# A change to a kernel

A Trainium2 kernel in raw Bass. Each change is traced through the code before it is run; then its result is given, and at the end why.

## The inputs

From the reference program:

~~~python
D_MODEL = 1024
BATCH = 1
SEQ = 512
DEPTH = 2
N_A_LAYERS = DEPTH // 2
N_B_LAYERS = DEPTH - N_A_LAYERS
HEAD_DIM = 64
EPS = 1e-6
ROPE_THETA = 10000.0
MLSTM_HEADS = 4
MLSTM_DV = (3 * D_MODEL // 4) // MLSTM_HEADS
MLSTM_DQK = MLSTM_DV // 2
MLSTM_QK_W = MLSTM_HEADS * MLSTM_DQK
MLSTM_V_W = MLSTM_HEADS * MLSTM_DV
MLSTM_CHUNK = 64
GATE_SOFTCAP = 15.0
M_INIT = -1e30
SWA_Q_HEADS = (3 * D_MODEL // 4) // HEAD_DIM
SWA_KV_HEADS = 4
SWA_Q_W = SWA_Q_HEADS * HEAD_DIM
SWA_KV_W = SWA_KV_HEADS * HEAD_DIM
SWA_WINDOW = 128
MEM_TOKENS = 256
MEM_HEADS = 4
MEM_HEAD_DIM = (D_MODEL // 4) // MEM_HEADS
MEM_W = MEM_HEADS * MEM_HEAD_DIM
A_IN_W = 2 * MLSTM_QK_W + 2 * MLSTM_V_W + 2 * MLSTM_HEADS + MEM_W
B_IN_W = SWA_Q_W + MEM_W
MIX_W = MLSTM_V_W + MEM_W
D_FF = ((8 * D_MODEL // 3 + 255) // 256) * 256
CHUNK = 64
Q_BLOCK = 128
N_MIXERS = 2
HEAD_DIM_2 = 128
N_MEM = 256
MEM_WIDTH = MEM_HEADS * HEAD_DIM_2
MIX_WIDTH = 2 * D_MODEL
CONV_WIDTH = MIX_WIDTH - MEM_WIDTH
def setup_inputs(seed=0):
    out = dict(first_inputs(seed))
    for name, value in second_inputs(seed + 1).items():
        if name != "x":
            out[name + "_2"] = value
    return out
def setup_inputs(seed=0):
    import zlib
    import numpy as np
    out = dict(_drawn_inputs(seed))
    spreads = {}
    factors = {'sinks_b': 6.921,
     'mem_ln_g_2': 7.032,
     'mem_ln_b_2': 8.0,
     'a_conv_b_2': 8.0,
     'a_ln_g_2': 6.067,
     'a_ln_b_2': 8.0,
     'a_post_b_2': 3.908,
     'b_w_mkv_2': 4.938,
     'b_post_b_2': 5.681}
    for name, (base, spread) in spreads.items():
        noise = np.random.default_rng([zlib.crc32(name.encode()), seed]).standard_normal(out[name].shape)
        drawn = base * np.exp(spread * noise) if base else spread * noise
        out[name] = __import__('jax').numpy.asarray(drawn.astype(out[name].dtype))
    for name, factor in factors.items():
        out[name] = (out[name] * factor).astype(out[name].dtype)
    return out
~~~

## The kernel

This version passes the check below. Parts that the changes do not touch are left out, as marked.

~~~python
import math
import numpy as np
import concourse.bass as bass
from concourse import mybir
F32 = mybir.dt.float32
F32R = mybir.dt.float32r
I32 = mybir.dt.int32
ALU = mybir.AluOpType
AF = mybir.ActivationFunctionType
AX = mybir.AxisListType
P = 128
D = 1024
KB = D // P
SEQ = 512
NT = SEQ // P
MEMT = 2
MEM = MEMT * P
EPS = 1e-6
LN_EPS = 1e-5
NEG = -1e30
UNIT = 2048
# ... lines 22 to 31 stand in the diff
FB = DFF // P
CONVW, TAPS = 1536, 31
CB = CONVW // P
AH = 12
# ... lines 36 to 51 left out
K_ID, K_ONE = 0, 128
# ... lines 53 to 80 left out
A_SLOTS = [("a_glu", 0), ("a_glu", 1), ("a_glu", 2), ("a_glu", 10), ("a_glu", 3), ("a_mem_q", 0), ("a_glu", 4),
# ... lines 82 to 95 left out
U = {key: at for at, key in enumerate(ORDERED)}
# ... lines 97 to 107 left out
    def mark(self, *event, by=1):
        self.n += by
        if event:
            assert event not in self.table, event
            self.table[event] = self.name, self.n
        return self.sem, by
    def so_far(self):
        return self.name, self.n
# ... lines 116 to 118 left out
    def wait_ge(self, name, value):
        if value > self.covered.get(name, 0):
            self.covered[name] = value
            self.engine.wait_ge(self.tallies[name].sem, value)
# ... lines 123 to 125 left out
def staggered(count, delays):
    return [[(s, step - delays[s]) for s in reversed(range(len(delays))) if 0 <= step - delays[s] < count]
            for step in range(count + delays[-1])]
Y_ORDER = [*range(AH, MIXB), *range(AH)]
def build(nc, x_in, mem_in, mem2_in, pos_in, cols_in, rows_in, const_in, weights_in, out, known):
    pe, act, dve, pool, sp = nc.tensor, nc.scalar, nc.vector, nc.gpsimd, nc.sync
    events, banks_of, tallies = {}, {}, {}
# ... lines 133 to 135 left out
    def after(*event):
        return known["events"][event] if known else ("loaded", 1)
# ... lines 138 to 143 left out
    T, A, V, G = tally("group_full"), tally("act_done"), tally("dve_done"), tally("pool_done")
    PE, ACT, DVE, POOL, SP = (Waits(e, tallies) for e in (pe, act, dve, pool, sp))
    mem_park = nc.dram_tensor("mem_park", (2, P, 2048), F32, kind="Internal").ap()
    at = [16512]
    def place(name, shape, dtype=F32, offset=None):
        size = 4 * int(np.prod(shape[1:]))
        if offset is None:
            offset, at[0] = at[0], at[0] + (size + 31) // 32 * 32
        return nc.alloc_sbuf_tensor_at(name, shape, dtype, offset=offset)
# ... lines 153 to 155 left out
    row_b = place("row_b", [P, D])
    small = place("small", [P, 256])
    rotary = place("rotary", [P, 2, NT, 32])
    minus_half = small[:, 240:256]
# ... lines 160 to 162 left out
    small_rows = place("small_rows", [P, 32])
    x_res = place("x_res", [P, NT, D])
    x_base = at[0]
    XH = place("XH", [P, KB, SEQ], F32R)
    XL = place("XL", [P, KB, SEQ], F32R)
    RAW = [place(f"RAW{j}", [P, UNIT]) for j in range(2)]
    WH = [place(f"WH{j}", [P, UNIT], F32R) for j in range(2)]
    WL = [place(f"WL{j}", [P, UNIT], F32R) for j in range(2)]
    big = at[0]
    BIG = (229344 - big) // 32 * 32
# ... lines 173 to 180 stand in the diff
    squares_junk = [place(f"squares_junk{j}", [P, LV], offset=big + 95040 + 768 * j) for j in range(2)]
    angles = place("angles", [P, 384], offset=big + 32768)
# ... lines 183 to 189 left out
    mix_late = [place("mix_late", [P, 2, 512], offset=big + 2 * FB * SEQ * 4), row_b[:, :].rearrange("p (t d) -> p t d", t=2)]
    KVH = place("KVH", [P, KB, SEQ], F32R, offset=big + 16384)
    KVL = place("KVL", [P, KB, SEQ], F32R, offset=big + 61440)
    proj = place("proj", [P, NT, A_IN], offset=big)
# ... lines 194 to 202 left out
    mixed = place("mixed", [P, NT, D], offset=big + 61568)
    mqT = place("mqT", [P, 2, SEQ], offset=big + 77952)
# ... lines 205 to 209 left out
    Y = place("Y", [P, MIXB, SEQ], offset=big)
# ... lines 211 to 242 left out
    silu = [row_b[:, 0:512], row_b[:, 512:1024]]
    bank = [nc.alloc_psum_tensor(f"bank{b}", [P, SEQ], F32) for b in range(8)]
    ident = const[:, K_ID:K_ID + P]
    ones = const[:, K_ONE:K_ONE + P]
    def col(base, k):
        return cols[:, base + k:base + k + 1]
    def stat(kind, i):
# ... lines 250 to 256 stand in the diff
            PE.wait_ge(*after("emptied", *held[b]))
        held[b] = group
        banks_of[group] = b
        return bank[b]
    def bank_of(*group):
        return bank[known["banks"][group] if known else 0]
    split, lowered, lowered_pool = [0], [0], [U[A_SLOTS[2]]]
    def load_units_sp():
        for u in range(2, N_UNITS):
            SP.wait_ge("split_lo", u - 1)
# ... lines 267 to 269 left out
    def split_act():
        u, j = split[0], split[0] % 2
        if u >= N_UNITS:
            return
        split[0] += 1
        ACT.wait_ge(*unit_there(u))
        ACT.wait_ge("unit_used", u - 1)
        act.activation(WH[j][:, :], RAW[j][:, :], AF.Copy).then_inc(*hi.mark())
# ... lines 278 to 289 left out
    def split_quarter_act(q):
        u, j = split[0], split[0] % 2
        s = slice(q * UNIT // 4, (q + 1) * UNIT // 4)
        if q == 0:
            ACT.wait_ge(*unit_there(u))
            ACT.wait_ge("unit_used", u - 1)
        last = q == 3
        part = act.activation(WH[j][:, s], RAW[j][:, s], AF.Copy)
        part.then_inc(*(hi.mark() if last else A.mark("quarter", u, q)))
        split[0] += last
    def lower_quarter_dve(q):
        u, j = lowered[0], lowered[0] % 2
        s = slice(q * UNIT // 4, (q + 1) * UNIT // 4)
        last = q == 3
        if last:
            DVE.wait_ge("split_hi", u + 1)
        else:
            DVE.wait_ge(*after("quarter", u, q))
        part = dve.tensor_tensor(WL[j][:, s], RAW[j][:, s], WH[j][:, s].bitcast(F32), ALU.subtract)
        part.then_inc(*(lo.mark() if last else V.mark()))
        lowered[0] += last
    def three_passes(ps, ah, al, bh, bl, first, last):
        pe.matmul(ps, ah, bh, start=first, stop=False)
        pe.matmul(ps, ah, bl, start=False, stop=False)
        return pe.matmul(ps, al, bh, start=False, stop=last)
    FEATURE_STEPS = 18
    def feature_step_pe(k, u, n=SEQ, widths=(P, P), first=0, source=None, half=None,
                        ring="product"):
        xh, xl = source or (XH, XL)
        at = 0
        if half is not None:
            n, first, at = SEQ // 2, SEQ // 2 * half, SEQ // 2 * half
# ... lines 322 to 337 left out
    def chunk_tile_pe(u, group, t, k0, n, k_blocks, tokens, per_unit=4, first=0, ring="product", last=False):
        ks, j = range(k0, min(k0 + per_unit, k_blocks)), u % 2
        if k0 == 0:
            take_bank(ring, *group, t)
        ps = bank[banks_of[(*group, t)]]
        for kb in ks:
            th, tl, k = tokens(kb)
            tt = slice(first + t * P, first + (t + 1) * P)
            s = slice((kb - k0) * n, (kb - k0 + 1) * n)
            mm = three_passes(ps[:, 0:n], th[:, k, tt], tl[:, k, tt], WH[j][:, s], WL[j][:, s],
                              kb == 0, kb == k_blocks - 1)
        if ks[-1] == k_blocks - 1:
            mm.then_inc(*(used if last else T).mark("full", *group, t))
        elif last:
            mm.then_inc(*used.mark())
    def chunk_unit_pe(u, group, k0, n, k_blocks, tiles, tokens, per_unit=4, first=0, ready=None, ring="product"):
# ... lines 354 to 362 left out
    def from_x(kb):
# ... lines 364 to 368 left out
    def chunk_out_act(group, tiles, dst, sums=None, units=1):
# ... lines 370 to 393 left out
    def first_loads_pool():
# ... lines 395 to 398 left out
        pool.dma_start(small_rows[:, 0:2 * LH + SH],
                       rows_in[R_GATE:N_ROWS].rearrange("(a n) -> a n", a=1).partition_broadcast(P)
                       ).then_inc(*pooled.mark("small_rows", by=16))
    def load_row_pool(which, start, name, n=D):
        dst, there = {"a": (row_a, in_row_a), "b": (row_b, in_row_b)}[which]
        src = rows_in[start:start + n].rearrange("(a n) -> a n", a=1).partition_broadcast(P)
        pool.dma_start(dst[:, 0:n], src).then_inc(*there.mark("row", name, by=16))
    def root_pool(v, eps, name):
        pool.tensor_tensor(v, v, eps[:, 0:v.shape[-1]] if known else eps, ALU.add).then_inc(*G.mark())
        POOL.wait_ge(*G.so_far())
        pool.tensor_tensor(v, v, minus_half[:, 0:v.shape[-1]] if known else v, ALU.pow).then_inc(*G.mark("root", *name))
    def inverse_root_dve(v, eps, name):
        dve.tensor_scalar(v, v, eps, None, ALU.add).then_inc(*V.mark("spread", *name))
        DVE.wait_ge(*after("root", *name))
    def inverse_root_pool(v, name):
        POOL.wait_ge(*after("spread", *name))
# ... lines 415 to 437 stand in the diff
                              high[:, s[0], s[1]].bitcast(F32), ALU.subtract).then_inc(*V.mark("emptied", *name, t, half))
    def last_mix(t):
# ... lines 440 to 492 left out
    def tail_act(name, group, pre, high=None):
# ... lines 494 to 506 left out
    def tail_dve(name, group, mixes, row, parts=None):
# ... lines 508 to 535 left out
        for first in range(0, NT, 2):
# ... lines 537 to 557 left out
        for kb in range(KB):
# ... lines 559 to 563 left out
        for kb in range(KB):
# ... lines 565 to 568 left out
        for kb in range(KB):
# ... lines 570 to 573 left out
    def turn_memory2_pe():
        PE.wait_ge(*after("m2_scaled"))
        for pair in range(KB // 2):
            ps = take_bank("spare", "m2", pair)
            for q in range(2 * MEMT):
                half, t = divmod(q, MEMT)
# ... lines 580 to 585 left out
        for kb in range(KB):
# ... lines 587 to 591 left out
        for kb in range(KB):
# ... lines 593 to 616 left out
        for layer in range(2):
# ... lines 618 to 634 left out
        for layer in range(2):
# ... lines 636 to 660 left out
        for layer in range(2):
# ... lines 662 to 730 left out
    gates = scr[:, 0:32].rearrange("p (t g) -> p t g", g=8)
# ... lines 732 to 735 left out
    LAST = 5
    def in_a_unit_pe(i, b):
        chunk_unit_pe(U["in_a", 2 * i + b], ("in_a", i), 4 * b, A_CHUNK, KB, NT, from_x)
    def in_a_pe():
        PE.wait_ge("split_lo", U["in_a", 0] + 1)
        for t in range(NT):
# ... lines 742 to 757 stand in the diff
    def in_a_tile_act(i, t):
        ACT.wait_ge(*after("full", "in_a", i, t))
        act.activation(proj[:, t, i * A_CHUNK:(i + 1) * A_CHUNK], bank_of("in_a", i, t)[:, 0:A_CHUNK], AF.Copy).then_inc(
            *A.mark("emptied", "in_a", i, t))
    def in_a_act():
# ... lines 763 to 809 stand in the diff
        for t in range(NT):
            for s in range(t + 1):
                mm = pe.matmul(ps[:, t * 4:t * 4 + 4], const[:, K_TRI:K_TRI + P] if s == t else ones, nlf[:, s, :],
                               start=s == 0, stop=s == t)
        mm.then_inc(*T.mark("full", "log_sums"))
    def c_rows_pe():
        for h in range(LH):
            PE.wait_ge(*after("diag", h))
            ps = take_bank("spare", "c_row", h)
            pe.matmul(ps[:, :], ones, diag[:, h, :], start=True, stop=True).then_inc(*T.mark("full", "c_row", h))
    def lstm_gates_act():
        ACT.wait_ge(*after("gate_sum"))
        act.activation(gates, gates, AF.Tanh, scale=1.0 / SOFTCAP).then_inc(*A.mark())
        ACT.wait_ge(*A.so_far())
        act.activation(e_f, gates[:, :, 4:8], AF.Exp, scale=-SOFTCAP).then_inc(*A.mark())
        ACT.wait_ge(*A.so_far())
        act.activation(nlf, e_f, AF.Ln, bias=1.0).then_inc(*A.mark("log_forget"))
    def c_rows_act():
        for h in range(LH):
            ACT.wait_ge(*after("full", "c_row", h))
            act.activation(c_row[:, h, :], bank_of("c_row", h)[:, :], AF.Copy).then_inc(*A.mark("emptied", "c_row", h))
    def gate_sum_dve():
# ... lines 832 to 838 stand in the diff
        dve.tensor_copy(scr[:, 96:112], bank_of("log_sums")[:, 0:16]).then_inc(*V.mark("emptied", "log_sums"))
        DVE.wait_ge(*V.so_far())
        dve.scalar_tensor_tensor(out=cc, in0=gates[:, :, 0:4], scalar=SOFTCAP, in1=nb, op0=ALU.mult,
                                 op1=ALU.add).then_inc(*V.mark())
        DVE.wait_ge(*V.so_far())
        for h in range(LH):
            for t in range(NT):
                dve.tensor_scalar(diag[:, h, t * P:(t + 1) * P], ident, cc[:, t, h:h + 1], None, ALU.mult).then_inc(
# ... lines 847 to 859 stand in the diff
    def last_columns_pe(t, b, q):
        u, kb = U["in_a", 2 * LAST + b], 4 * b + q
        if kb == 0:
            PE.wait_ge("split_lo", u + 2)
            take_bank("beside", "in_a", LAST, t)
        s, tt = slice(q * A_CHUNK, (q + 1) * A_CHUNK), slice(t * P, (t + 1) * P)
        mm = three_passes(bank[banks_of["in_a", LAST, t]][:, 0:A_CHUNK], XH[:, kb, tt], XL[:, kb, tt], WH[u % 2][:, s],
                          WL[u % 2][:, s], kb == 0, kb == KB - 1)
        if kb == KB - 1:
# ... lines 869 to 917 stand in the diff
            mm = pe.transpose(ps[:, c * P:(c + 1) * P], S[:, c * P:(c + 1) * P], ident)
        mm.then_inc(*T.mark("full", "turn", *name))
    def turn_scores_act(name, dst, w):
        ACT.wait_ge(*after("full", "turn", *name))
# ... lines 922 to 932 stand in the diff
                if stage == 0:
# ... lines 934 to 969 stand in the diff
                    dve.tensor_scalar(stat(1, i), stat(0, i), -1.0, None, ALU.mult).then_inc(*V.mark("lstm_max", j))
                elif stage == 1:
                    DVE.wait_ge(*after("lstm_exp", j))
                    DVE.wait_ge(*after("full", "lstm", j))
                    if i >= 4:
                        DVE.wait_ge(*after("full", *turned(i - 4)[0]))
                    dve.tensor_tensor_reduce(S_of(i, w), bank_of("lstm", j)[:, 0:w], T_of(i, w), 1.0, 0.0, ALU.mult,
                                             ALU.add, stat(2, i)).then_inc(*V.mark("emptied", "lstm", j))
                    DVE.wait_ge(*V.so_far())
                    dve.scalar_tensor_tensor(out=stat(2, i), in0=stat(2, i), scalar=-1.0, in1=stat(2, i), op0=ALU.mult,
                                             op1=ALU.max).then_inc(*V.mark())
                    DVE.wait_ge(*V.so_far())
# ... lines 982 to 994 stand in the diff
        if stage == 0:
            r = slice(64 * (h % 2), 64 * (h % 2) + 64)
            ps = take_bank(ring, "mem", layer, k)
            pe.matmul(ps[:, 0:MEM], qb(h // 2)[r, t * P:(t + 1) * P], mem_kv1[layer][r, 0, h // 2, :], start=True,
                      stop=True).then_inc(*T.mark("full", "mem", layer, k))
        elif stage == 2:
            PE.wait_ge(*after("mem_recip", layer, k))
            turn_scores_pe(("mem", layer, k), S_of(i, MEM, layer), MEM, ring)
        elif stage == 3:
# ... lines 1004 to 1009 left out
    def memory_job_act(stage, i, k, layer, turned_before=()):
        if stage == 0:
            ACT.wait_ge(*after("mem_max", layer, k))
            if turned_before:
                ACT.wait_ge(*after("full", *turned_before))
            act.activation(S_of(i, MEM, layer), bank_of("mem", layer, k)[:, 0:MEM], AF.Exp, bias=stat(1, i), scale=HD ** -0.5,
                           accum_out=stat(2, i)).then_inc(*A.mark("emptied", "mem", layer, k))
        elif stage == 2:
            turn_scores_act(("mem", layer, k), T_of(i, MEM, layer), MEM)
    def memory_job_dve(stage, i, k, layer):
        t, h = MEM_JOBS[k]
        if stage == 0:
            DVE.wait_ge(*after("full", "mem", layer, k))
            dve.tensor_reduce(stat(0, i), bank_of("mem", layer, k)[:, 0:MEM], AX.X, ALU.max).then_inc(*V.mark())
            DVE.wait_ge(*V.so_far())
            dve.tensor_scalar(stat(1, i), stat(0, i), -HD ** -0.5, None, ALU.mult).then_inc(*V.mark("mem_max", layer, k))
        elif stage == 1:
            DVE.wait_ge(*after("emptied", "mem", layer, k))
            dve.reciprocal(stat(4, i), stat(2, i)).then_inc(*V.mark("mem_recip", layer, k))
        elif stage == 3:
            DVE.wait_ge(*after("full", "mem_out", layer, k))
            dve.tensor_scalar(mixed[:, t, 768 + h * 64:832 + h * 64], bank_of("mem_out", layer, k)[:, 0:64], stat(4, i),
                              None, ALU.mult).then_inc(*V.mark("emptied", "mem_out", layer, k))
    head_squares = small[:, 64:80]
    def head_square_act(j):
        t, h = divmod(j, LH)
        if j >= 2:
            ACT.wait_ge(*after("head_squared", j - 2))
        ACT.wait_ge(*after("emptied", "lstm_out", j))
# ... lines 1039 to 1062 stand in the diff
        POOL.wait_ge(*after("m1_squared"))
        load_row_pool("a", R_MIXPOST[0], "mix_post0")
        head_norm_pool()
    def turn_mixed_pe(layer, ready):
        for event in ready:
            PE.wait_ge(*after(*event))
        for kb in range(KB):
            ps = take_bank("spare", "mixed", layer, kb)
            for t in range(NT):
                mm = pe.transpose(ps[:, t * P:(t + 1) * P], mixed[:, t, kb * P:(kb + 1) * P], ident)
            mm.then_inc(*T.mark("full", "mixed", layer, kb))
    def turn_mixed_act(layer):
        for kb in range(KB):
            ACT.wait_ge(*after("full", "mixed", layer, kb))
            act.activation(XH[:, kb, :], bank_of("mixed", layer, kb)[:, :], AF.Copy).then_inc(*A.mark("high", "mixed", layer, kb))
    def turn_mixed_dve(layer):
        for kb in range(KB):
            DVE.wait_ge(*after("high", "mixed", layer, kb))
# ... lines 1081 to 1098 stand in the diff
        if layer:
            turn_mixed_act(layer)
        split_act()
        for t in range(NT):
            mix_squares_act(("out", layer, 0), 0, t, out_mix)
        split_act()
        tail_act(("n1", layer), ("out", layer, 1), True)
    def out_first_dve(layer):
# ... lines 1107 to 1109 left out
        DVE.wait_ge(*after("row", f"mix_post{layer}"))
# ... lines 1111 to 1114 left out
    def out_first_pool(layer, row_free):
        POOL.wait_ge(*after(*row_free))
        load_row_pool("b", R_FFNPRE[layer], f"ffn_pre{layer}")
        tail_pool(("n1", layer), True)
# ... lines 1119 to 1148 left out
            dve.tensor_tensor(silu[i % 2], silu[i % 2], bank_of(u, 1)[:, :], ALU.mult).then_inc(*V.mark("emptied", u, 1))
# ... lines 1150 to 1205 left out
    def turn_all_pe(name, src, blocks, ring="spare"):
# ... lines 1207 to 1216 left out
        for first in range(0, NT, 2):
# ... lines 1218 to 1234 left out
        for first in range(0, NT, 2):
# ... lines 1236 to 1250 left out
    def rotate_dve(buf, heads, group, first, name, tiles=range(NT), scratch=0):
# ... lines 1252 to 1281 left out
    for e, (layer, unit, k) in enumerate(BESIDE):
# ... lines 1283 to 1287 left out
    def beside(n, lag=0):
# ... lines 1289 to 1293 left out
        layer, unit, k = BESIDE[e]
# ... lines 1295 to 1315 left out
        layer, unit, k = BESIDE[e]
# ... lines 1317 to 1335 left out
        for layer in range(2):
# ... lines 1337 to 1340 left out
    def sliding_pe():
# ... lines 1342 to 1349 left out
        for n, step in enumerate(SLIDE_ORDER):
# ... lines 1351 to 1353 left out
            other = beside(n)
# ... lines 1355 to 1386 left out
        for n, step in enumerate(SLIDE_ORDER):
# ... lines 1388 to 1405 left out
        for n, step in enumerate(SLIDE_ORDER):
# ... lines 1407 to 1441 left out
        for step in range(count + 6):
# ... lines 1443 to 1447 left out
    def second_memory_job(layer, t, h, S_ring, T_ring, i):
        kv = kv2[layer]
        return dict(query=Y[:, AH + h, t * P:(t + 1) * P], keys=kv[:, h * MEM:(h + 1) * MEM], width=MEM,
                    value=lambda c: kv[:, 1024 + 512 * c + h * P:1024 + 512 * c + (h + 1) * P], S=S_ring[i % len(S_ring)],
                    T=T_ring[i % len(T_ring)], out=Y[:, AH + h, t * P:(t + 1) * P], bias=None, rings=(len(S_ring), len(T_ring)))
    def job_pe(stage, name, i, job, ring="spare"):
# ... lines 1454 to 1543 left out
    def back_pe(name, c, first=0):
# ... lines 1545 to 1552 left out
        for row in rows:
# ... lines 1554 to 1680 left out
    def conv_act():
        for s in range(1, SUM_SLOT):
            a_unit_act(s - 1)
            split_act()
            jobs, taps = jobs_in(s), apart_in(s)
# ... lines 1686 to 1703 left out
        for step, now in enumerate(staggered(CB, (0, 2, 3))):
# ... lines 1705 to 1722 left out
        dve.tensor_tensor(conv_in[c][:, PAD:PAD + SEQ], glu_buffer(c), bank_of(u, 0)[:, :], ALU.mult).then_inc(*V.mark("emptied", u, 0))
    def tap_dve(c, k):
        so_far, source = bank[4 + c % 2][:, :], conv_in[c][:, k:k + SEQ]
# ... lines 1726 to 1735 left out
    def a_slot_dve(s):
        key, taps, jobs = A_SLOTS[s - 1], taps_in(s), jobs_in(s)
# ... lines 1738 to 1779 left out
        for step, now in enumerate(staggered(CB, (0, 2, 3))):
# ... lines 1781 to 1798 left out
        for step in range(NT + 1):
# ... lines 1800 to 1830 left out
        ps = take_bank("spare", "values")
# ... lines 1832 to 1834 left out
        ps = take_bank("spare", "wi")
# ... lines 1836 to 1950 left out
    def sparse_jobs():
        jobs = []
# ... lines 1953 to 1968 left out
    def gate_b_pe():
        for event in (("sel", NT - 1), ("kv2", 1), ("emptied", U["b_mem_q", 1], 1)):
            PE.wait_ge(*after(*event))
        jobs = sparse_jobs()
# ... lines 1973 to 1981 left out
    def gate_b_act():
        ACT.wait_ge(*after("sel", NT - 1))
        jobs = sparse_jobs()
# ... lines 1985 to 1998 left out
    def gate_b_dve():
        jobs = sparse_jobs()
# ... lines 2001 to 2015 left out
        for step in staggered(MIXB, (0, 1)):
# ... lines 2017 to 2031 left out
        for step in staggered(MIXB, (0, 1)):
# ... lines 2033 to 2097 left out
        gate_b_dve()
        last_dve()
    def program_pool():
# ... lines 2101 to 2107 stand in the diff
        out_first_pool(1, ("normed", "n3", NT - 1))
        feed_forward_pool(1, False)
        conv_pool()
# ... lines 2111 to 2118 left out
def pack_weights(a):
# ... lines 2120 to 2126 left out
    def token_chunks(names, w, n, per_unit=4):
        r = rows_of(w)
        parts = [(c, k) for c in range(0, w.shape[1], n) for k in range(0, r.shape[1], per_unit)]
        for key, (c, k) in zip(names, parts, strict=True):
            put(key, r[:, k:k + per_unit, c:c + n])
# ... lines 2132 to 2140 left out
    def names(matrix, count, *layer):
        return [(matrix, *layer, i) for i in range(count)]
    def pairs_of(matrix):
        return [(matrix, c, i) for c in range(2) for i in range(4)]
    def memory_first(w):
        return np.concatenate([w[AH * P:], w[:AH * P]])
    def run(start, blocks):
        return [((start + 2 * P * i, P), (start + 2 * P * i + P, P)) for i in range(blocks // 2)]
    for layer in range(2):
        feature_blocks([("mem_kv", layer, 0)], a["w_mem_kv"][layer], run(0, 2))
        token_chunks([("mem_kv", layer, 1)], a["w_mem_kv"][layer][:, 256:], 256, per_unit=8)
    for layer, w in enumerate((a["a_w_mkv_2"][0], a["b_w_mkv_2"][0])):
# ... lines 2153 to 2159 stand in the diff
        token_chunks(names("out", 4, layer), a["w_out"][layer], 512)
        feature_blocks(names("ffn_in", FB, layer), a["w_ffn_in"][layer], [((j * P, P), (DFF + j * P, P)) for j in range(FB)])
        token_chunks(names("ffn_out", 12, layer), a["w_ffn_out"][layer], 512)
# ... lines 2163 to 2166 left out
    token_chunks(pairs_of("a_out"), memory_first(a["a_w_out_2"][0]), 512)
# ... lines 2168 to 2179 left out
    return np.stack([units[key] for key in ORDERED])
# ... lines 2181 to 2209 left out
~~~

## The check

Each version is built for the chip and then run in the instruction-level simulator with its race detector on. The run must end, and the outputs must be finite and agree with the reference within bounds. A version can fail by a data race, a semaphore race, a deadlock, NaN or inf, wrong values, a read of memory that it has not written, or a refusal by the build. The simulator fills memory that was never written with NaN and refuses most reads of bytes that still belong to an earlier tile.

## Change 1, to the kernel above

~~~diff
--- before.py
+++ after.py
@@ -22,10 +22,10 @@
 LH, LQK, LV = 4, 96, 192
 A_IN = 2 * LH * LQK + 2 * LH * LV + 2 * LH + 256
 A_CHUNK = A_IN // 6
-COL_QK = 2 * LH
-COL_MQ = COL_QK + 2 * LH * LQK
-COL_O = COL_MQ + 256
-COL_V = COL_O + LH * LV
+COL_O = 2 * LH
+COL_MQ = COL_O + LH * LV
+COL_QK = COL_MQ + 256
+COL_V = COL_QK + 2 * LH * LQK
 SOFTCAP = 15.0
 SH, SKV, HD = 12, 4, 64
 DFF = 2816
@@ -173,8 +173,9 @@
     assert BIG >= 2 * FB * SEQ * 4 + 4096, BIG
     S_buf = [place(f"S{j}", [P, SEQ], offset=x_base + 2048 * j) for j in range(4)]
     T_buf = [place(f"T{j}", [P, SEQ], offset=x_base + 8192 + 2048 * j) for j in range(4)]
-    S_lstm = [place(f"Sl{j}", [P, SEQ], offset=big + 4 * (j * A_IN + COL_QK)) for j in range(4)]
-    T_lstm = [place(f"Tl{j}", [P, SEQ], offset=big + 4 * (j * A_IN + COL_QK) + 2048) for j in range(4)]
+    S_lstm = [place(f"Sl{j}", [P, SEQ], offset=big + 4 * (j * A_IN + COL_MQ)) for j in range(4)]
+    T_lstm = [place(f"Tl{j}", [P, SEQ], offset=big + 4 * (j * A_IN + COL_MQ) + 2048)[:, :] for j in range(4)]
+    T_lstm += [row_b[:, 0:SEQ], row_b[:, SEQ:2 * SEQ]]
     c_row = place("c_row", [P, LH, SEQ], offset=big + 82048)
     diag = place("diag", [P, LH, SEQ], offset=big + 61568)
     scr = place("scr", [P, 176], offset=big + 94336)
@@ -250,7 +251,7 @@
         return small[:, 16 + 8 * kind + i % 8:17 + 8 * kind + i % 8]
     turn, held = {}, {}
     def take_bank(ring, *group):
-        first, count = {"product": (0, 4), "spare": (4, 4), "all": (0, 8), "beside": (0, 2), "six": (2, 6), "jobs": (6, 2), "sums": (7, 1)}[ring]
+        first, count = {"product": (0, 4), "spare": (4, 4), "all": (0, 8), "beside": (0, 2), "six": (2, 6), "five": (3, 5), "third": (2, 1), "fourth": (3, 1), "jobs": (6, 2), "sums": (7, 1)}[ring]
         b = first + turn.get(ring, 0) % count
         turn[ring] = turn.get(ring, 0) + 1
         if b in held:
@@ -415,23 +416,23 @@
         pool.tensor_tensor(v, v, minus_half[:, 0:v.shape[-1]] if known else v, ALU.pow).then_inc(*G.mark("root", *name))
     def normed_rows(name):
         return xn_first if name == ("n0",) else xn
-    def turn_tile_pe(name, src, t, ring="spare"):
-        for half in range(2):
+    def turn_tile_pe(name, src, t, ring="spare", halves=range(2)):
+        for half in halves:
             ps = take_bank(ring, *name, t, half)
             for q in range(4):
                 kb = 4 * half + q
                 mm = pe.transpose(ps[:, q * P:(q + 1) * P], src[:, t, kb * P:(kb + 1) * P], ident)
             mm.then_inc(*T.mark("full", *name, t, half))
-    def parts_of_tile_act(name, t, high=None):
+    def parts_of_tile_act(name, t, high=None, halves=range(2)):
         high = XH if high is None else high
-        for half in range(2):
+        for half in halves:
             ACT.wait_ge(*after("full", *name, t, half))
             act.activation(high[:, 4 * half:4 * half + 4, t * P:(t + 1) * P],
                            bank_of(*name, t, half)[:, :].rearrange("p (q n) -> p q n", q=4),
                            AF.Copy).then_inc(*A.mark("high", *name, t, half))
-    def parts_of_tile_dve(name, t, parts=None):
+    def parts_of_tile_dve(name, t, parts=None, halves=range(2)):
         high, low = parts or (XH, XL)
-        for half in range(2):
+        for half in halves:
             DVE.wait_ge(*after("high", *name, t, half))
             s = slice(4 * half, 4 * half + 4), slice(t * P, (t + 1) * P)
             dve.tensor_tensor(low[:, s[0], s[1]], bank_of(*name, t, half)[:, :].rearrange("p (q n) -> p q n", q=4),
@@ -742,16 +743,19 @@
             PE.wait_ge(*after("emptied", "n0", t, 1))
             chunk_tile_pe(U["in_a", 0], ("in_a", 0), t, 0, A_CHUNK, KB, from_x, last=t == NT - 1)
         in_a_unit_pe(0, 1)
-        for i in range(1, 3):
-            for b in range(2):
-                in_a_unit_pe(i, b)
+        in_a_unit_pe(1, 0)
+        in_a_unit_pe(1, 1)
         log_sums_pe()
+        in_a_unit_pe(2, 0)
+        in_a_unit_pe(2, 1)
         in_a_unit_pe(3, 0)
-        proj_turn_pe()
+        c_rows_pe()
         in_a_unit_pe(3, 1)
-        c_rows_pe()
-        for b in range(2):
-            in_a_unit_pe(4, b)
+        in_a_unit_pe(4, 0)
+        queries_turn_pe()
+        keys_turn_pe(range(2 * LH - 1))
+        in_a_unit_pe(4, 1)
+        keys_turn_pe([2 * LH - 1])
     def in_a_out_act(i):
         for t in range(NT):
             in_a_tile_act(i, t)
@@ -763,47 +767,68 @@
         for i in range(LAST):
             split_act()
             if i == 3:
-                proj_turn_act()
-            in_a_out_act(i)
-            split_act()
+                c_rows_act()
+            elif i == 4:
+                queries_turn_act()
+                keys_turn_act(range(2 * LH - 1))
+            for t in range(NT):
+                if (i, t) == (LAST - 1, NT - 1):
+                    split_act()
+                in_a_tile_act(i, t)
+            if i < LAST - 1:
+                split_act()
             if i == 0:
                 lstm_gates_act()
-            elif i == 3:
-                c_rows_act()
-        for t in range(NT):
-            o = proj[:, t, COL_O:COL_O + 768]
-            ACT.wait_ge(*after("emptied", "in_a", LAST - 1, t))
-            act.activation(o, o, AF.Sigmoid).then_inc(*A.mark("o_gate", t))
+            elif i == 1:
+                output_gate_act()
+        keys_turn_act([2 * LH - 1])
     def in_a_dve():
         for i in range(LAST):
             lower_dve()
-            if i == 3:
+            if i == 2:
                 lstm_sums_dve()
             lower_dve()
             if i == 0:
                 gate_sum_dve()
-    def proj_turn_pe():
+            elif i == 1:
+                output_gate_dve()
+    def output_gate_act():
+        for t in range(NT):
+            o = proj[:, t, COL_O:COL_O + LH * LV]
+            ACT.wait_ge(*after("emptied", "in_a", 1, t))
+            act.activation(o, o, AF.Sigmoid).then_inc(*A.mark("o_gate", t))
+    def output_gate_dve():
+        DVE.wait_ge(*after("row", "mlstm"))
+        for t in range(NT):
+            o = proj[:, t, COL_O:COL_O + LH * LV]
+            DVE.wait_ge(*after("o_gate", t))
+            dve.tensor_tensor(o, o, row_b[:, 0:LH * LV], ALU.mult).then_inc(*V.mark("head_factor", t))
+    def queries_turn_pe():
         for t in range(NT):
             PE.wait_ge(*after("emptied", "in_a", 2, t))
-        for h in range(2 * LH):
+        for c in range(2):
+            ps = take_bank("spare", "mq", c)
+            for t in range(NT):
+                mm = pe.transpose(ps[:, t * P:(t + 1) * P], proj[:, t, COL_MQ + c * P:COL_MQ + (c + 1) * P], ident)
+            mm.then_inc(*T.mark("full", "mq", c))
+    def queries_turn_act():
+        for c in range(2):
+            ACT.wait_ge(*after("full", "mq", c))
+            act.activation(mqT[:, c, :], bank_of("mq", c)[:, :], AF.Copy).then_inc(*A.mark("emptied", "mq", c))
+    def keys_turn_pe(heads):
+        for t in range(NT):
+            PE.wait_ge(*after("emptied", "in_a", 3 if heads[0] == 0 else 4, t))
+        for h in heads:
             ps = take_bank("spare", "qk", h)
             for t in range(NT):
                 at = COL_QK + h * LQK
                 mm = pe.transpose(ps[0:LQK, t * P:(t + 1) * P], proj[:, t, at:at + LQK], ident)
             mm.then_inc(*T.mark("full", "qk", h))
-        for c in range(2):
-            ps = take_bank("spare", "mq", c)
-            for t in range(NT):
-                mm = pe.transpose(ps[:, t * P:(t + 1) * P], proj[:, t, COL_MQ + c * P:COL_MQ + (c + 1) * P], ident)
-            mm.then_inc(*T.mark("full", "mq", c))
-    def proj_turn_act():
-        for h in range(2 * LH):
+    def keys_turn_act(heads):
+        for h in heads:
             ACT.wait_ge(*after("full", "qk", h))
             act.activation(qkT[0:LQK, h, :], bank_of("qk", h)[0:LQK, :], AF.Copy,
                            scale=1.0 if h < LH else LQK ** -0.5).then_inc(*A.mark("emptied", "qk", h))
-        for c in range(2):
-            ACT.wait_ge(*after("full", "mq", c))
-            act.activation(mqT[:, c, :], bank_of("mq", c)[:, :], AF.Copy).then_inc(*A.mark("emptied", "mq", c))
     def log_sums_pe():
         PE.wait_ge(*after("log_forget"))
         ps = take_bank("spare", "log_sums")
@@ -832,7 +857,7 @@
         for t in range(NT):
             DVE.wait_ge(*after("emptied", "in_a", 0, t))
         for t in range(NT):
-            dve.tensor_tensor(gates[:, t, :], proj[:, t, 0:COL_QK], small_rows[:, 0:8], ALU.add).then_inc(
+            dve.tensor_tensor(gates[:, t, :], proj[:, t, 0:2 * LH], small_rows[:, 0:8], ALU.add).then_inc(
                 *(V.mark("gate_sum") if t == NT - 1 else V.mark()))
     def lstm_sums_dve():
         DVE.wait_ge(*after("full", "log_sums"))
@@ -847,13 +872,16 @@
                     *(V.mark("diag", h) if t == NT - 1 else V.mark()))
     FIRST_JOBS = [(kind, 4 * t + h) for t in range(NT) for kind, h in
                   (("lstm", 0), ("lstm", 1), ("mem", 0), ("lstm", 2), ("mem", 1), ("lstm", 3), ("mem", 2), ("mem", 3))]
-    FIRST_ORDER = staggered(len(FIRST_JOBS), (0, 2, 3, 4))
+    FIRST_PE = staggered(len(FIRST_JOBS), (0, 1, 3, 5))
+    FIRST_ACT = staggered(len(FIRST_JOBS), (1, 3, 5))
+    FIRST_DVE = staggered(len(FIRST_JOBS), (0, 2, 5, 8))
     PER_TILE = 2 * LH
-    NORM_STEP, TURN_STEP = PER_TILE + 3, PER_TILE + 4
+    TURN_STEPS = {PER_TILE * t + 12 + 2 * half: (t, half) for t in range(NT) for half in range(2)}
     def S_of(i, w, layer=0):
         return (S_buf if layer else S_lstm)[i % 4][:, 0:w]
     def T_of(i, w, layer=0):
-        return (T_buf if layer else T_lstm)[i % 4][:, 0:w]
+        ring = T_buf if layer else T_lstm
+        return ring[i % len(ring)][:, 0:w]
     def turned(i):
         kind, k = FIRST_JOBS[i]
         return (("turn", "lstm", k), ("lstm_out", k)) if kind == "lstm" else (("turn", "mem", 0, k), ("mem_out", 0, k))
@@ -869,49 +897,70 @@
             mm.then_inc(*(used if t == NT - 1 else T).mark("full", "in_a", LAST, t))
         elif (t, q) == (NT - 1, 3):
             mm.then_inc(*used.mark())
-    LAST_COLUMNS = [(t, b, q) for t in range(1, NT) for b in range(2) for q in range(4)]
-    QUARTERS_FROM = len(LAST_COLUMNS) + 1
+    FIRST_FILL = {first + q: (what, t, b, q) for first, what, t, b in (
+        (0, "in_a", 1, 1), (4, "in_a", 2, 0), (8, "in_a", 3, 0), (12, "in_a", 2, 1), (17, "out", 0, 0), (21, "in_a", 3, 1),
+        (26, "out", 1, 0), (33, "out", 2, 0)) for q in range(4)}
+    LAST_READY = {what[1]: n for n, what in FIRST_FILL.items() if what[0] == "in_a" and what[2:] == (1, 3)}
+    QUARTER_STEPS = {first + q: q for first in (13, 26) for q in range(4)}
+    def out_block_pe(t, b, q):
+        u, kb = U["out", 0, b], 4 * b + q
+        if q == 0:
+            PE.wait_ge("split_lo", u + 1)
+            PE.wait_ge(*after("emptied", "mixed", 0, t, 1))
+        if kb == 0:
+            take_bank("beside" if t < 2 else "third", "out", 0, 0, t)
+        s, tt = slice(q * 512, (q + 1) * 512), slice(t * P, (t + 1) * P)
+        three_passes(bank[banks_of["out", 0, 0, t]][:, :], XH[:, kb, tt], XL[:, kb, tt], WH[u % 2][:, s], WL[u % 2][:, s],
+                     kb == 0, kb == KB - 1)
+    def beside_first_pe(what, t, b, q):
+        if what == "in_a":
+            last_columns_pe(t, b, q)
+        else:
+            out_block_pe(t, b, q)
     def mlstm_pe():
-        for b in range(2):
+        for t, b in ((0, 0), (1, 0), (0, 1)):
             for q in range(4):
-                last_columns_pe(0, b, q)
+                last_columns_pe(t, b, q)
         for h in range(LH):
             PE.wait_ge(*after("emptied", "c_row", h))
-        for n, step in enumerate(FIRST_ORDER):
-            other = LAST_COLUMNS[n:n + 1]
+        PE.wait_ge(*after("emptied", "qk", 2 * LH - 1))
+        for n in range(max(max(TURN_STEPS), len(FIRST_PE)) + 1):
+            ring = "six" if n < 33 else "five"
+            step, other = FIRST_PE[n] if n < len(FIRST_PE) else [], [FIRST_FILL[n]] if n in FIRST_FILL else []
             for stream, k in woven(len(step), len(other)):
                 if stream == 1:
-                    last_columns_pe(*other[k])
+                    beside_first_pe(*other[k])
                     continue
                 stage, i = step[k]
                 kind, j = FIRST_JOBS[i]
                 if kind == "mem":
-                    memory_job_pe(stage, i, j, 0, lambda c: mqT[:, c, :], "six")
+                    if stage != 1:
+                        memory_job_pe(stage, i, j, 0, lambda c: mqT[:, c, :], ring)
                     continue
                 t, h = divmod(j, LH)
                 w = (t + 1) * P
-                if stage == 0:
-                    ps = take_bank("six", "lstm", j)
+                if stage == 1:
+                    ps = take_bank(ring, "lstm", j)
                     pe.matmul(ps[:, 0:w], qkT[0:LQK, h, t * P:(t + 1) * P], qkT[0:LQK, LH + h, 0:w], start=True,
                               stop=True).then_inc(*T.mark("full", "lstm", j))
                 elif stage == 2:
                     PE.wait_ge(*after("emptied", "lstm", j))
-                    turn_scores_pe(("lstm", j), S_of(i, SEQ), w, "six")
+                    turn_scores_pe(("lstm", j), S_of(i, SEQ), w, ring)
                 elif stage == 3:
                     PE.wait_ge(*after("emptied", "turn", "lstm", j))
                     PE.wait_ge(*after("emptied", "in_a", LAST, t))
-                    ps = take_bank("six", "lstm_out", j)
+                    ps = take_bank(ring, "lstm_out", j)
                     for s in range(t + 1):
                         mm = pe.matmul(ps[:, 0:LV], T_of(i, SEQ)[:, s * P:(s + 1) * P],
                                        proj[:, s, COL_V + h * LV:COL_V + (h + 1) * LV], start=s == 0, stop=s == t)
                     mm.then_inc(*T.mark("full", "lstm_out", j))
-            if n >= TURN_STEP and (n - TURN_STEP) % PER_TILE == 0:
-                turn_mixed_tile_pe((n - TURN_STEP) // PER_TILE, "six")
-        turn_mixed_tile_pe(NT - 1, "six")
-    def turn_mixed_tile_pe(t, ring):
-        PE.wait_ge(*after("head_normed", t))
-        PE.wait_ge(*after("emptied", "mem_out", 0, 4 * t + 3))
-        turn_tile_pe(("mixed", 0), mixed, t, ring)
+            if n in TURN_STEPS:
+                turn_mixed_half_pe(*TURN_STEPS[n], ring)
+    def turn_mixed_half_pe(t, half, ring):
+        PE.wait_ge(*after("head_normed", 4 * t + 2 + half))
+        if half:
+            PE.wait_ge(*after("emptied", "mem_out", 0, 4 * t + 3))
+        turn_tile_pe(("mixed", 0), mixed, t, ring, [half])
     def turn_scores_pe(name, S, w, ring="all"):
         ps = take_bank(ring, "turn", *name)
         for c in range(w // P):
@@ -922,11 +971,12 @@
         act.activation(dst, bank_of("turn", *name)[:, 0:w], AF.Copy).then_inc(*A.mark("emptied", "turn", *name))
     def mlstm_act():
         in_a_tile_act(LAST, 0)
-        for n, step in enumerate(FIRST_ORDER):
-            for stage, i in step:
+        for n in range(max(max(TURN_STEPS), len(FIRST_ACT)) + 1):
+            for stage, i in FIRST_ACT[n] if n < len(FIRST_ACT) else []:
                 kind, j = FIRST_JOBS[i]
                 if kind == "mem":
-                    memory_job_act(stage, i, j, 0, turned(i - 4)[0] if i >= 4 else ())
+                    if stage < 2:
+                        memory_job_act(2 * stage, i, j, 0, turned(i - 4)[0] if i >= 4 else ())
                     continue
                 t, h = divmod(j, LH)
                 w = (t + 1) * P
@@ -934,36 +984,36 @@
                     ACT.wait_ge(*after("lstm_max", j))
                     act.activation(T_of(i, w), T_of(i, w), AF.Exp, bias=stat(1, i)).then_inc(*A.mark())
                     act.activation(stat(3, i), nb[:, t, h:h + 1], AF.Exp, bias=stat(1, i)).then_inc(*A.mark("lstm_exp", j))
-                elif stage == 2:
+                elif stage == 1:
                     turn_scores_act(("lstm", j), T_of(i, w), w)
-                elif stage == 3:
+                else:
                     ACT.wait_ge(*after("full", "lstm_out", j))
                     ACT.wait_ge(*after("lstm_recip", j))
                     act.activation(mixed[:, t, h * LV:(h + 1) * LV], bank_of("lstm_out", j)[:, 0:LV], AF.Copy,
                                    scale=stat(4, i)).then_inc(*A.mark("emptied", "lstm_out", j))
                     head_square_act(j)
-            if n and LAST_COLUMNS[n - 1:n] and LAST_COLUMNS[n - 1][1:] == (1, 3):
-                in_a_tile_act(LAST, LAST_COLUMNS[n - 1][0])
-            if QUARTERS_FROM <= n < QUARTERS_FROM + 8:
-                split_quarter_act((n - QUARTERS_FROM) % 4)
-            if n >= TURN_STEP and (n - TURN_STEP) % PER_TILE == 0:
-                parts_of_tile_act(("mixed", 0), (n - TURN_STEP) // PER_TILE)
-        parts_of_tile_act(("mixed", 0), NT - 1)
+            for t in range(1, NT):
+                if LAST_READY[t] == n - 1:
+                    in_a_tile_act(LAST, t)
+            if n in QUARTER_STEPS:
+                split_quarter_act(QUARTER_STEPS[n])
+            if n in TURN_STEPS:
+                t, half = TURN_STEPS[n]
+                parts_of_tile_act(("mixed", 0), t, halves=[half])
     def mlstm_dve():
-        DVE.wait_ge(*after("emptied", "mq", 1))
-        for h in range(LH):
-            DVE.wait_ge(*after("emptied", "c_row", h))
-        for n, step in enumerate(FIRST_ORDER):
-            for stage, i in step:
+        DVE.wait_ge(*after("emptied", "qk", 2 * LH - 1))
+        for n in range(max(max(TURN_STEPS) + 1, len(FIRST_DVE)) + 1):
+            for stage, i in FIRST_DVE[n] if n < len(FIRST_DVE) else []:
                 kind, j = FIRST_JOBS[i]
                 if kind == "mem":
-                    memory_job_dve(stage, i, j, 0)
+                    if stage < 3:
+                        memory_job_dve((0, 1, 3)[stage], i, j, 0)
                     continue
                 t, h = divmod(j, LH)
                 w = (t + 1) * P
                 if stage == 0:
-                    if i >= 4:
-                        DVE.wait_ge(*after("full", *turned(i - 4)[1]))
+                    if i >= len(T_lstm):
+                        DVE.wait_ge(*after("full", *turned(i - len(T_lstm))[1]))
                     dve.tensor_tensor_reduce(T_of(i, w), c_row[:, h, 0:w], const[:, K_CAUS + 512 - w:K_CAUS + 512], 1.0,
                                              NEG, ALU.add, ALU.max, stat(0, i)).then_inc(*V.mark())
                     DVE.wait_ge(*V.so_far())
@@ -982,13 +1032,13 @@
                     dve.tensor_scalar(stat(2, i), stat(2, i), stat(3, i), None, ALU.max).then_inc(*V.mark())
                     DVE.wait_ge(*V.so_far())
                     dve.reciprocal(stat(4, i), stat(2, i)).then_inc(*V.mark("lstm_recip", j))
-            if QUARTERS_FROM < n <= QUARTERS_FROM + 8:
-                lower_quarter_dve((n - 1 - QUARTERS_FROM) % 4)
-            if n >= NORM_STEP and (n - NORM_STEP) % PER_TILE == 0:
-                head_norm_dve((n - NORM_STEP) // PER_TILE)
-            if n >= TURN_STEP and (n - TURN_STEP) % PER_TILE == 0:
-                parts_of_tile_dve(("mixed", 0), (n - TURN_STEP) // PER_TILE)
-        parts_of_tile_dve(("mixed", 0), NT - 1)
+                elif stage == 3:
+                    head_norm_dve(j)
+            if n - 1 in QUARTER_STEPS:
+                lower_quarter_dve(QUARTER_STEPS[n - 1])
+            if n - 1 in TURN_STEPS:
+                t, half = TURN_STEPS[n - 1]
+                parts_of_tile_dve(("mixed", 0), t, halves=[half])
     MEM_JOBS = [(t, h) for t in range(NT) for h in range(4)]
     def memory_job_pe(stage, i, k, layer, qb, ring):
         t, h = MEM_JOBS[k]
@@ -1039,24 +1089,20 @@
         act.activation(squares_junk[j % 2][:, :], mixed[:, t, h * LV:(h + 1) * LV], AF.Square, scale=LV ** -0.5,
                        accum_out=head_squares[:, j:j + 1]).then_inc(*A.mark("head_squared", j))
     def head_norm_pool():
-        for t in range(NT):
-            mean_squares = head_squares[:, 4 * t:4 * t + 4]
-            POOL.wait_ge(*after("head_squared", 4 * t + 3))
-            pool.tensor_scalar(mean_squares, mean_squares, EPS, None, ALU.add).then_inc(*G.mark())
+        for j in range(LH * NT):
+            mean_square = head_squares[:, j:j + 1]
+            POOL.wait_ge(*after("head_squared", j))
+            pool.tensor_scalar(mean_square, mean_square, EPS, None, ALU.add).then_inc(*G.mark())
             POOL.wait_ge(*G.so_far())
-            pool.tensor_tensor(mean_squares, mean_squares, minus_half[:, 0:4], ALU.pow).then_inc(*G.mark("head_root", t))
-    def head_norm_dve(t):
-        DVE.wait_ge(*after("head_root", t))
-        DVE.wait_ge(*after("row", "mlstm"))
-        for h in range(LH):
-            s = slice(h * LV, (h + 1) * LV)
-            dve.scalar_tensor_tensor(out=mixed[:, t, s], in0=mixed[:, t, s],
-                                     scalar=head_squares[:, 4 * t + h:4 * t + h + 1], in1=row_b[:, s],
-                                     op0=ALU.mult, op1=ALU.mult).then_inc(*V.mark())
-        DVE.wait_ge(*V.so_far())
-        DVE.wait_ge(*after("o_gate", t))
-        dve.tensor_tensor(mixed[:, t, 0:768], mixed[:, t, 0:768], proj[:, t, COL_O:COL_O + 768], ALU.mult).then_inc(
-            *V.mark("head_normed", t))
+            pool.tensor_tensor(mean_square, mean_square, minus_half[:, 0:1], ALU.pow).then_inc(*G.mark("head_root", j))
+    def head_norm_dve(j):
+        t, h = divmod(j, LH)
+        s = slice(h * LV, (h + 1) * LV)
+        DVE.wait_ge(*after("head_root", j))
+        DVE.wait_ge(*after("head_factor", t))
+        dve.scalar_tensor_tensor(out=mixed[:, t, s], in0=mixed[:, t, s], scalar=head_squares[:, j:j + 1],
+                                 in1=proj[:, t, COL_O + h * LV:COL_O + (h + 1) * LV], op0=ALU.mult,
+                                 op1=ALU.mult).then_inc(*V.mark("head_normed", j))
     def mlstm_pool():
         POOL.wait_ge(*after("normed", "n0", NT - 1))
         load_row_pool("b", R_MLSTM, "mlstm", LH * LV)
@@ -1081,18 +1127,18 @@
             dve.scalar_tensor_tensor(out=XL[:, kb, :], in0=bank_of("mixed", layer, kb)[:, :], scalar=1.0,
                                      in1=XH[:, kb, :].bitcast(F32), op0=ALU.mult, op1=ALU.subtract).then_inc(
                 *V.mark("emptied", "mixed", layer, kb))
-    LATE_TILE = [(0, 0), (1, 0), (2, 0), (0, 1), (1, 1), (3, 0), (2, 1), (3, 1)]
+    LATE_TILE = [(0, 1), (1, 1), (3, 0), (2, 1), (3, 1)]
     def out_first_pe(layer, ready=()):
         if layer:
             turn_mixed_pe(layer, ready)
             PE.wait_ge(*after("emptied", "mixed", layer, KB - 1))
             chunk_pe(U["out", layer, 0], ("out", layer, 0), 512, KB, NT, from_x)
         else:
+            PE.wait_ge("split_lo", U["out", 0, 1] + 1)
             for t, b in LATE_TILE:
-                if t == 0:
-                    PE.wait_ge("split_lo", U["out", 0, b] + 1)
                 PE.wait_ge(*after("emptied", "mixed", 0, t, 1))
-                chunk_tile_pe(U["out", 0, b], ("out", 0, 0), t, 4 * b, 512, KB, from_x, last=t == NT - 1)
+                chunk_tile_pe(U["out", 0, b], ("out", 0, 0), t, 4 * b, 512, KB, from_x, ring="fourth",
+                              last=t == NT - 1)
         tail_pe(("n1", layer), ("out", layer, 1), U["out", layer, 2], 0, KB, from_x, True)
         head_pe(("n1", layer), U["ffn_in", layer, 0], True)
     def out_first_act(layer):
@@ -2101,7 +2147,7 @@
         first_loads_pool()
         memory_keys_pool()
         mlstm_pool()
-        out_first_pool(0, ("head_normed", NT - 1))
+        out_first_pool(0, ("full", "mem_out", 0, 15))
         feed_forward_pool(0, True)
         second_norm_row_pool()
         sliding_pool()
@@ -2153,7 +2199,7 @@
         feature_blocks(names("mem2_kv", 2, layer), w, run(0, 4))
         token_chunks([("mem2_kv", layer, 2 + i) for i in range(2)], w[:, 512:], 512)
     q_k, v, o, gates, mq = np.split(a["w_in_a"][0], np.cumsum([2 * LH * LQK, LH * LV, LH * LV, 2 * LH]), axis=1)
-    token_chunks(names("in_a", 12), np.concatenate([gates, q_k, mq, o, v], axis=1), A_CHUNK)
+    token_chunks(names("in_a", 12), np.concatenate([gates, o, mq, q_k, v], axis=1), A_CHUNK)
     token_chunks(names("kv", 2), a["w_kv"], 512)
     token_chunks(names("in_b", 4), a["w_in_b"][0], 512)
     for layer in range(2):
~~~

### Trace

1. Hunks in order.
 - Constants: the proj columns become gates 0-8, O 8-776, MQ 776-1032, QK 1032-1800, V 1800-2568.
 - Buffers: S_lstm and T_lstm start at COL_MQ; T gains two halves of row_b (ring of 6).
 - take_bank: new rings "five" (banks 3-7), "third" (2), "fourth" (3).
 - turn_tile and parts_of_tile take halves.
 - in_a order for PE, ACT, DVE; the output gate is formed early and multiplied by the norm row in place; queries and keys turn separately.
 - New job schedules; FIRST_FILL puts out blocks beside the jobs; quarter splits move.
 - head_norm runs per head; LATE_TILE shrinks to five; row_free changes; weight columns are reordered.

2. Columns. A_CHUNK = 2568/6 = 428, so chunk bounds are 428, 856, 1284, 1712, 2140. O ends at 776, inside chunk 1; the sigmoid waits `"emptied", "in_a", 1, t`, and chunk 0 was counted earlier on the same tally. MQ ends at 1032, in chunk 2, which is what queries_turn_pe waits for. Head 6 of QK ends at 1704 < 1712, so chunk 3 suffices; head 7 is 1704-1800 and waits for chunk 4. The packer's `[gates, o, mq, q_k, v]` has the same order.

3. Do S and T cover live columns? S is columns 776-1288 and T is 1288-1800, exactly MQ plus QK. O and V stay outside. The first write is by DVE after `"emptied", "qk", 2 * LH - 1`, which follows the last transpose and also the c_row and mq copies in ACT's count. The late in_a tile 5 starts at 2140. This closes.

4. in_a order, units numbered 0-11. Ten splits in the loop cover units 2-11, if units 0 and 1 are prepared before it, which the waits for units 10 and 11 in last_columns_pe agree with. At i=1 DVE lowers 4 and 5, then waits o_gate; ACT reaches it after split 5, needing unit 3 used. PE needs nothing further from DVE for that. At i=2 DVE lowers 6, then waits log_sums, which PE issues after unit 3. c_rows follows unit 6; ACT's split 8 needs unit 6, then c_rows_act frees PE for unit 7. At i=4, split 10 needs unit 8, already before queries_turn_pe. Split 11 sits before tile (4,3) and needs unit 9, whose last tile increments `used` itself. Head 7 comes after tile (4,3) on both engines. No cycle.

5. T ring of 6 with row_b. DVE waits `turned(i - len(T_lstm))[1]`. For a mem job, ACT writes T(i) after turn i on PE (step i+3), later than out(i-6) at PE step i-1, and the Trainium skill states that matmuls complete in program order. Is the mlstm row still needed in row_b? Its only readers are now the head_factor multiplies. The first T use of row_b is job 4 (mem): its turn waits mem_recip, a later DVE count. Job 5 is DVE's own write, after `V.so_far()` waits. At the end, jobs 28 and 29 use row_b; out(29) precedes mem_out 15 (job 31) on PE, so `("full", "mem_out", 0, 15)` guards the ffn_pre DMA.

6. Job steps. At step n PE does scores of mem n and lstm n-1, turn n-3, out n-5. Turn waits DVE step n-1; out waits ACT step n-2. DVE stage 1 of i waits ACT and PE step i+1 and turn(i-4) at PE step i-1. The mem tail on DVE waits PE step n. The stat ring is 8: stat(4,i) is read at step i+5 and rewritten at i+10, after a wait on ACT's step i+9. S, ring 4, keeps its wait on turn i-4. These close.

7. "six" banks: takes per n mod 8 are 2,3,4,2,5,2,5,3, mixed halves included. The tightest case is n mod 8 = 6: six takes before each lie out(n-1), emptied by ACT at n-1, turn(n-1), and the mixed half of n-2, emptied by DVE at n-1. At 4, the last take meets mem_out of n-1, emptied by DVE at n-1. None needs the future. From n=33 "five" starts at bank 3 and waits on `held[b]`; its holders drain by step 32.

8. Mixed halves. Columns 0-512 need heads 0-2: `4*t+2`. Job 3 is normed at DVE step 11, turned at 12; head 3 (job 5) at 13, turned at 14. For tile 3: head 15 is job 29, DVE step 37, PE step 38; mem_out 15 is at 36. The DVE loop reaches 40 and takes the half of 38 at 39. XH tile 3 is overwritten from step 36, while the last in_a read is step 24 and ACT waits the later turn.

9. Fills. In_a uses "beside": tiles 0-3 on alternating banks, then out 0 and out 1. The bank for tile 2 (n=4) is freed before the loop; for tile 3 (n=8) at ACT step 4; for out 0 (17) at ACT 16; for out 1 (26) at ACT 25. Unit 10's `used` mark is at n=11, all b=0 blocks before it; unit 11's at 24. Quarters at 13 and 26 therefore find their slots free. V for tile t is needed at PE steps 13, 21, 29 and is ready at ACT 4, 16, 25. Out blocks read XH after DVE steps 15, 23, 31, before 17, 26, 33.

10. Can n=17 block? The fill waits `split_lo`, whose q=3 is lowered at the end of DVE step 17. That DVE step first does job 12 (mem 1 of tile 1), waiting mem_out from PE step 17 stage 3. PE's list is reversed, so stage 3 comes first in the step, and the fill blocks it only if `woven(4, 1)` puts the second stream ahead of everything. woven is left out. Any even spreading puts one item among four after the first; then only turn 14 and scores 16 remain behind it, and DVE step 17 asks for neither (stage 1 is job 15, stage 0 is lstm job 17, which waits out 11 from PE step 16). ACT's q=3 is at step 16, needing PE step 16. This is the one narrow point.

11. LATE_TILE. Tiles 0-2 had b=0 in the fills; (3,0) takes bank 3, last held by mem_out 15, and marks unit out 0 used after all b=0 reads. b=1 goes over all tiles, (3,1) last, marking full on `used`. Keys `("out", 0, 0, t)` match; `start` was true only at kb 0. Tiles end in banks 0,1,2,3.

12. head_norm per head: pool works on `[P,1]` columns, with a wait between add and pow. The SBUF inputs mixed and proj are whole-partition operands. The product mixed × root × (sigmoid × row) equals the old one, reassociated. The PE wait on `emptied mixed` and DVE's own waits order the rest.

13. Weighing. No fault was found. The riskiest new access is the reuse of row_b as T slots, closed by head_factor's V count ahead of the first turn, and by mem_out 15 before the DMA. The residual risk is the unprinted order inside woven at n=17. The forecast is a pass.

Verdict before the run: it passes the check (chance of passing: 85 in 100).

### Result

The version passed the check. It also gave the right result on a Trainium2 chip.

## Why change 1 passed

A near version failed with a data race:

~~~text
RaceCondition: Single-core race (core 0)
READ(mem_kv1_0_100) without proper synchronization with prior op WRITE(Tl5_82) which is DVE instruction #126, but this READ is only synchronized with DVE instructions through #122.
Prior Instruction I-13625 : DVE TENSOR_TENSOR_REDUCE_ADD_MAX out=[dt.float32@Tl5_82_set:[[512, 128], [1, 128]], dt.float32@small_53_set+21:[[256, 128], [1, 1]]] in=[dt.float32@c_row_83_set+1536:[[2048, 128], [1, 128]], dt.float32@const_49_set+1024:[[1292, 128], [1, 128]], -1000000000000000000000000000000, 1] isa_opcode=174 verify=True op_name=TENSOR_TENSOR_REDUCE_ADD_MAX rd1_en=True subdim=0 shape=CustomDveShape.TTSS imm2=0.0 row=2 perf_max=0 stateful=False 
[cut]
~~~

From that version to this one:

~~~diff
--- before.py
+++ after.py
@@ -175,6 +175,6 @@
     T_buf = [place(f"T{j}", [P, SEQ], offset=x_base + 8192 + 2048 * j) for j in range(4)]
     S_lstm = [place(f"Sl{j}", [P, SEQ], offset=big + 4 * (j * A_IN + COL_MQ)) for j in range(4)]
-    T_lstm = [place(f"Tl{j}", [P, SEQ], offset=o) for j, o in enumerate(
-        [big + 4 * (j * A_IN + COL_MQ) + 2048 for j in range(4)] + [big + 41088, big + 43136])]
+    T_lstm = [place(f"Tl{j}", [P, SEQ], offset=big + 4 * (j * A_IN + COL_MQ) + 2048)[:, :] for j in range(4)]
+    T_lstm += [row_b[:, 0:SEQ], row_b[:, SEQ:2 * SEQ]]
     c_row = place("c_row", [P, LH, SEQ], offset=big + 82048)
     diag = place("diag", [P, LH, SEQ], offset=big + 61568)
@@ -2148,5 +2148,5 @@
         memory_keys_pool()
         mlstm_pool()
-        out_first_pool(0, ("head_factor", NT - 1))
+        out_first_pool(0, ("full", "mem_out", 0, 15))
         feed_forward_pool(0, True)
         second_norm_row_pool()
~~~

The easiest place to break is the two extra T slots, since a ring of six needs space that no live tensor uses. The near version put them at `big + 41088` and `big + 43136`. The first is exactly where `proj` ends (4 × 2568 × 4 bytes), but neither slot is free. The message names the pair: DVE #126 writes Tl5 for job 5 (`c_row` offset 1536 is head 3, `small` offset 21 is stat(0, 5)), and a read of mem_kv1_0 is ordered only through DVE #122. The memory keys and values are still being read there.

This version uses `row_b[:, SEQ:2 * SEQ]` and its lower half. The rule, from the code, is that the old readers must finish before a reused slot is written, and the next owner must wait for the slot's last reader.

- The only earlier readers of the mlstm row are the `head_factor` multiplies. They precede job 5's DVE write and, through `mem_recip`, job 4's ACT write.
- The last jobs in `row_b` are 28 and 29. PE reads them before job 31, so `("full", "mem_out", 0, 15)` holds back the `ffn_pre` load.

With T in `row_b`, the old event `("head_factor", NT - 1)` would not cover those reads (that combination was not run).

The trace in hindsight. The forecast was right. Step 5 decided it, with both ends of the `row_b` reuse.

Step 4 is false in "c_rows_act frees PE for unit 7". The four `c_row` takes use a ring of four banks, so none of them waits for another `c_row`. PE first needs an emptied `c_row` bank in `queries_turn_pe`, after unit 8. ACT reaches `c_rows_act` by then, so the conclusion stands.

Step 7 is false in "turn(n-1)" for n mod 8 = 6. The five takes there meet the turn, lstm score, mem score and mixed half of n-2, then out(n-1). A take meets turn(n-1) at n mod 8 = 7.

Step 10 is false in "That DVE step first does job 12". `staggered` reverses the stages, so job 9's `head_norm_dve` comes first. Its wait is met earlier, and the conclusion stands.

Step 10 rested on the unprinted `woven`, and step 4 on the start of the split count and on `chunk_unit_pe`. The pass settles that no deadlock arises from either.

To carry over. When a ring of scratch slots grows into another buffer, check who still reads those bytes at the first new write, and move the next owner's wait to the last read of the borrowed slots. The end of one tensor, as `proj` here, does not show that the bytes after it are free.
